# Two-layer modulated backbone with spatial gating, differential attention and latent attention

A Trainium2 kernel in Tile, and a series of changes to it. Each change is traced through the code, then its result is given.

The kernel takes 768 tokens (512 latent, 256 context) through two modulated layers and a final norm, and writes the 512 latent rows. Operands of most products are split into a high part and a low part, and `mm3` adds three `PE` products in PSUM; `ACT`, `DVE` and `POOL` do the splits, norms, softmax and gates. Most weights come by `SP` into two `raw` slots, while the generator `ada_rest` computes the remaining modulation vectors `AD` and `gT` a few steps at a time inside `load_w`. Pools on the left and right sides are opened and released phase by phase, with PSUM divided into two slots each of `mm`, `S` and `tr`. Semaphores come from the tracked reads and writes of each tile, and slots of a tag are passed on in code order.

## The inputs

The reference program's inputs, by name, type and shape:

~~~text
x: float32 [1, 512, 1024]
c: float32 [1, 1024]
ctx: float32 [1, 256, 1024]
c_ctx: float32 [1024]
norm_w: float32 [2, 1024]
ada_w: float32 [2, 1024, 3072]
ada_b: float32 [2, 3072]
even_w_in: float32 [1, 1024, 3584]
a_ws: float32 [1, 8, 128, 128]
a_bs: float32 [1, 8, 128]
a_ln_w: float32 [1, 512]
a_ln_b: float32 [1, 512]
b_lq1: float32 [1, 64]
b_lk1: float32 [1, 64]
b_lq2: float32 [1, 64]
b_lk2: float32 [1, 64]
b_subln_w: float32 [1, 128]
even_w_out: float32 [1, 1024, 1024]
odd_w_in: float32 [1, 1024, 1472]
c_q_norm_w: float32 [1, 256]
c_wq_b: float32 [1, 256, 1536]
c_kv_norm_w: float32 [1, 128]
c_wkv_b: float32 [1, 128, 2048]
odd_w_out: float32 [1, 1024, 1024]
final_w: float32 [1024]
~~~

## The kernel

This version passes the check below.

~~~python
import math
from contextlib import ExitStack
import numpy as np
import concourse.bass as bass
import concourse.tile as tile
from concourse import mybir
from concourse.masks import make_identity
from concourse._compat import with_exitstack
F32 = mybir.dt.float32
F32R = mybir.dt.float32r
AF = mybir.ActivationFunctionType
ALU = mybir.AluOpType
AX = mybir.AxisListType
PSUM = bass.MemoryType.PSUM
P = 128
D = 1024
NL = 512
NC_ = 256
NT = 768
LAM_INIT = 0.8 - 0.6 * math.exp(-0.3 * 0)
ROT = [i ^ 16 for i in range(32)]
KP0 = 4
KP1 = 1
RA = 4
RB = 2
RG = 3
RL = 2
WA = 1
WB = 0
C_SCALE = 192.0 ** -0.5
@with_exitstack
def tile_backbone(ctx: ExitStack, tc: tile.TileContext, a: dict, out: bass.AP):
    nc = tc.nc
    PE, ACT, DVE, POOL, SP = nc.tensor, nc.scalar, nc.vector, nc.gpsimd, nc.sync
    cst = ctx.enter_context(tc.tile_pool(name="cst", bufs=1))
    wp = ctx.enter_context(tc.tile_pool(name="wp", bufs=3))
    sp = ctx.enter_context(tc.tile_pool(name="sp", bufs=2))
    ps_mm = ctx.enter_context(tc.tile_pool(name="ps_mm", bufs=2, space=PSUM))
    ps_s = ctx.enter_context(tc.tile_pool(name="ps_s", bufs=2, space=PSUM))
    ps_t = ctx.enter_context(tc.tile_pool(name="ps_t", bufs=2, space=PSUM))
    n_ = [0]
    def nm(s):
        n_[0] += 1
        return f"{s}_{n_[0]}"
    def pool(name, side):
        return tc.alloc_tile_pool(name=name, bufs=1, side=side, reuse_waits="tile")
    def til(pl, shape, dt, tag, bufs=1):
        return pl.tile(shape, dt, tag=tag, name=nm(tag), bufs=bufs)
    def mm_ps():
        return ps_mm.tile([P, 512], F32, tag="mm", name=nm("mm"))
    def tr_ps():
        return ps_t.tile([P, 512], F32, tag="tr", name=nm("tr"))
    def small(n=8):
        return sp.tile([P, n], F32, tag=f"s{n}", name=nm("s"), bufs=12 if n == 8 else 2)
    def split(src, h, l, scale=None, eng=None):
        if scale is None:
            ACT.activation(h, src, AF.Copy)
            (eng or DVE).tensor_tensor(l, src, h.bitcast(F32), op=ALU.subtract)
        else:
            ACT.activation(h, src, AF.Copy, scale=scale)
            DVE.scalar_tensor_tensor(l, src, scale, h.bitcast(F32), op0=ALU.mult, op1=ALU.subtract)
    def silu2(dst, src):
        ACT.activation(dst, src, AF.Tanh, scale=0.5)
        DVE.scalar_tensor_tensor(dst, dst, 1.0, src, op0=ALU.add, op1=ALU.mult)
    def mm3(ps, lhs, rhs, first, last):
        (lh, ll), (rh, rl) = lhs, rhs
        PE.matmul(ps, lh, rh, start=first, stop=False)
        PE.matmul(ps, lh, rl, start=False, stop=False)
        PE.matmul(ps, ll, rh, start=False, stop=last)
    def const(name, shape):
        t = cst.tile(shape, F32, name=name + "_sb")
        SP.dma_start(t, a[name])
        return t
    cvec = const("cvec", [P, 8, 2])
    p_bg = pool("bg", "left")
    p_xt = pool("xt", "left")
    p_mix = pool("mix", "left")
    p_in = pool("in", "right")
    def load_ada(pl, ch, q, bufs):
        w = til(pl, [P, 4, 512], F32, "ada", bufs)
        SP.dma_start(w, a["ada"][ch, q].rearrange("p (k n) -> p k n", k=4))
        return w
    adaw = [[load_ada(p_in, 0, q, 5) for q in range(2)]]
    adab = const("adab", [P, 2, 6, 4])
    normw = const("normw", [P, 2, 8])
    xq = [til(p_in, [P, 6, 256], F32, "x", 4) for _ in range(4)]
    def load_x(t0, n):
        for j in range(4):
            SP.dma_start(xq[j][:, t0:t0 + n, :], a["x"][j][:, t0:t0 + n, :])
    def load_raw(src):
        raw = wp.tile([P, 1024], F32, tag="raw", name=nm("wr"), bufs=2)
        SP.dma_start(raw, src)
        return raw
    load_x(0, 4)
    wch = a["ew"]
    w0 = load_raw(wch[0])
    adaw.append([load_ada(p_in, 1, q, 5) for q in range(2)])
    load_x(4, 2)
    ident = cst.tile([P, P], F32, name="ident")
    make_identity(nc, ident)
    ones = cst.tile([P, 1], F32, name="ones")
    DVE.memset(ones, 1.0)
    mhalf = cst.tile([P, 32], F32, name="mhalf")
    DVE.memset(mhalf, -0.5)
    def rsqrt(dst, src, n):
        POOL.tensor_tensor(dst, src, mhalf[:, :n], op=ALU.pow)
    csil = cst.tile([P, 8, 2], F32, name="csil")
    ACT.activation(csil, cvec, AF.Silu)
    AD = cst.tile([P, 2, 6, 4, 2], F32, name="AD")
    gT = cst.tile([P, 2, 8, 2], F32, name="gT")
    def shift_of(li, kt, v):
        return AD[:, li, kt // 2, kt % 2, v:v + 1]
    def ada_acc(acc, w, kts, nv, first):
        for i, kt in enumerate(kts):
            for v in range(nv):
                if first and i == 0:
                    DVE.tensor_scalar(acc[:, v, :], w[:, i, :], csil[:, kt, v:v + 1], None, op0=ALU.mult)
                else:
                    DVE.scalar_tensor_tensor(acc[:, v, :], w[:, i, :], csil[:, kt, v:v + 1], acc[:, v, :],
                                             op0=ALU.mult, op1=ALU.add)
    pick = cst.tile([P, 2, 2], F32, name="pick")
    DVE.memset(pick, 0.0)
    for v in range(2):
        DVE.memset(pick[:, v, v:v + 1], 1.0)
    def ada_rows(acc, nv, w=None, kts=()):
        ps = tr_ps()
        for i, kt in enumerate(kts):
            PE.matmul(ps[:2, :], csil[:, kt, :], w[:, i, :], start=i == 0, stop=False)
        for v in range(nv):
            PE.matmul(ps[:2, :], pick[:, v, :], acc[:, v, :], start=v == 0 and not kts, stop=v == nv - 1)
        if len(kts) == KP0:
            DVE.tensor_copy(acc[:2, 0, :], ps[:2, :])
        else:
            ACT.activation(acc[:2, 0, :], ps[:2, :], AF.Copy)
    def ada_cols(li, j, acc, nv):
        r = acc[:2, 0, :]
        ps = tr_ps()
        for b in range(4):
            PE.transpose(ps[:, 2 * b:2 * b + 2], r[:, b * P:(b + 1) * P], ident[:2, :2])
        DVE.tensor_tensor(AD[:, li, j, :, :nv], ps[:, :8].rearrange("p (b v) -> p b v", v=2)[:, :, :nv],
                          adab[:, li, j, :].unsqueeze(2).to_broadcast([P, 4, nv]), op=ALU.add)
        if j < 4:
            DVE.scalar_tensor_tensor(gT[:, li, 2 * j:2 * j + 2, :], AD[:, li, j, 2:4, :], 1.0,
                                     normw[:, li, 2 * j:2 * j + 2].unsqueeze(2).to_broadcast([P, 2, 2]),
                                     op0=ALU.add, op1=ALU.mult)
    def ada_start(j, ws):
        kp = KP0 if j == 0 else KP1
        acc = til(p_in, [P, 2, 512], F32, "acc", 2)
        ada_acc(acc, ws[0][:, kp:, :], range(kp, 4), 2, True)
        ada_acc(acc, ws[1], range(4, 8), 2, kp == 4)
        ada_rows(acc, 2, ws[0], range(kp))
        ada_cols(0, j, acc, 2)
    def ada_chunks():
        for li, j, nv in [(0, 4, 2), (0, 5, 2)] + [(1, j, 2) for j in range(4)] + [(1, 4, 1), (1, 5, 1)]:
            acc = til(p_bg, [P, 2, 512], F32, "acc")
            for kt in range(8):
                w = til(p_bg, [P, 1, 512], F32, "ada", 3)
                SP.dma_start(w, a["ada"][6 * li + j, kt // 4].rearrange("p (k n) -> p k n", k=4)[:, kt % 4:kt % 4 + 1])
                ada_acc(acc, w, (kt,), nv, kt == 0)
                yield
            ada_rows(acc, nv)
            yield
            ada_cols(li, j, acc, nv)
            yield
    ada_rest = ada_chunks()
    rate = [0]
    def behind(n):
        for _ in range(n):
            next(ada_rest, None)
    def gate_rows(g, li, v):
        for j in range(2):
            ps = tr_ps()
            for b in range(4):
                PE.transpose(ps[:, b * P:(b + 1) * P], AD[:, li, 4 + j, b, v:v + 1].to_broadcast([P, P]), ident)
            DVE.tensor_scalar(g[:, j * 512:(j + 1) * 512], ps, 0.5, None, op0=ALU.mult)
    def ssq_quarter(xt, acc, j, t0, n):
        for t in range(t0, t0 + n):
            jk = sp.tile([P, 256], F32, tag="junk", name=nm("junk"))
            ACT.activation(jk, xt[:, t, :], AF.Square, accum_out=acc[:, t * 4 + j:t * 4 + j + 1])
    def rstd_of(acc, t0, n):
        s = small(8)
        DVE.tensor_reduce(s[:, :n], acc[:, t0 * 4:(t0 + n) * 4].rearrange("p (t j) -> p t j", j=4), axis=AX.X, op=ALU.add)
        r = small(8)
        DVE.tensor_scalar(s[:, :n], s[:, :n], 1.0 / D, 1e-6, op0=ALU.mult, op1=ALU.add)
        rsqrt(r[:, :n], s[:, :n], n)
        return r
    def rows_of(pl, r, n):
        rb = til(pl, [P, n * P], F32, f"rb{n}")
        ps = tr_ps()
        for t in range(n):
            PE.transpose(ps[:, t * P:(t + 1) * P], r[:, t:t + 1].to_broadcast([P, P]), ident)
        DVE.tensor_copy(rb, ps[:, :n * P])
        return rb
    def modulate(pl, li, xt, j, rb, xh, xl, v):
        t0, n = ((0, 4), (4, 2))[v]
        cols = slice(t0 * P, (t0 + n) * P)
        for i in range(2):
            kt = 2 * j + i
            ps = tr_ps()
            for t in range(n):
                PE.transpose(ps[:, t * P:(t + 1) * P], xt[:, t0 + t, i * P:(i + 1) * P], ident)
            m = til(pl, [P, NL], F32, "xm", 2)[:, :n * P]
            DVE.scalar_tensor_tensor(m, ps[:, :n * P], gT[:, li, kt, v:v + 1], rb, op0=ALU.mult, op1=ALU.mult)
            ACT.activation(xh[:, i, cols], m, AF.Identity, bias=shift_of(li, kt, v), scale=1.0)
            DVE.scalar_tensor_tensor(xl[:, i, cols], m, shift_of(li, kt, v), xh[:, i, cols].bitcast(F32),
                                     op0=ALU.add, op1=ALU.subtract)
    def load_w(src, pl=None, nb=0, eng=POOL, tags=("wo", "wo")):
        raw = load_raw(src)
        behind(rate[0])
        return split_w(raw, pl, nb, eng, tags)
    def split_w(raw, pl=None, nb=0, eng=POOL, tags=("wo", "wo")):
        if pl is None:
            h, l = (wp.tile([P, 1024], F32R, tag="w" + s, name=nm("w" + s)) for s in "hl")
        else:
            h, l = (til(pl, [P, 1024], F32R, t, nb) for t in tags)
        split(raw, h, l, eng=eng)
        return h, l
    def load_w256(srcs, pl=None, nb=0, eng=POOL):
        return [[x.rearrange("p (k n) -> p k n", k=4) for x in load_w(s, pl, nb, eng)] for s in srcs]
    def proj_tok(XT, w, pairs, evac):
        for p in pairs:
            ps = mm_ps().rearrange("p (i n) -> p i n", i=2)
            for i in range(2):
                t = 2 * p + i
                for kt in range(8):
                    XH, XL = XT[kt // 2]
                    s = (slice(None), kt % 2, slice(t * P, (t + 1) * P))
                    wh, wl = w[kt // 4]
                    mm3(ps[:, i, :], (XH[s], XL[s]), (wh[:, kt % 4, :], wl[:, kt % 4, :]), kt == 0, kt == 7)
            evac(p, ps)
    def proj_feat(XT, w, spans):
        h, l = (x.rearrange("p (k n) -> p k n", k=8) for x in w)
        res = []
        for t0, n in spans:
            ps = mm_ps()
            for kt in range(8):
                XH, XL = XT[kt // 2]
                s = (slice(None), kt % 2, slice(t0, t0 + n))
                mm3(ps[:, :n], (h[:, kt, :], l[:, kt, :]), (XH[s], XL[s]), kt == 0, kt == 7)
            res.append(ps[:, :n])
        return res
    SPANS = ((0, NL), (NL, NC_))
    def rope(pl, raw, dst):
        sh = til(pl, [P, NL], F32, "sh")
        DVE.stream_shuffle(sh, raw, ROT)
        POOL.tensor_tensor(dst, raw, cos, op=ALU.mult)
        POOL.tensor_tensor(sh, sh, sin, op=ALU.mult)
        DVE.tensor_tensor(dst, dst, sh, op=ALU.add)
    def half(r0):
        return slice(r0, r0 + 64)
    def stack_q(pl, q, n):
        qs = til(pl, [P, 2, n], F32R, "qs", 2)
        for m in range(2):
            a_, b_ = half(64 * m), half(64 - 64 * m)
            ACT.activation(qs[a_, m, :], q[a_, :n], AF.Copy)
            DVE.tensor_tensor(qs[b_, m, :], q[a_, :n], qs[a_, m, :].bitcast(F32), op=ALU.subtract)
        return qs
    def softmax_exp(S, e, sm, col, K):
        nmx = small(8)
        v = S if K == NT else S[:, :1, :]
        w = 384 if K == NT else 256
        DVE.tensor_reduce(nmx[:, :1], v[:, :, :w], axis=AX.XY, op=ALU.max, negate=True)
        ACT.activation(e.rearrange("p (c k) -> p c k", k=w), v[:, :, :w], AF.Exp, bias=nmx[:, :1],
                       scale=1.0, accum_out=sm[:, col:col + 1])
    def s_chunks(K):
        return ((0, 0, 384), (1, 384, 384)) if K == NT else ((0, NL, 256),)
    ada_start(0, adaw[0])
    acc = small(24)
    def ssq_vector(j, t):
        jk = til(p_in, [P, 256], F32, "jk", 2)
        DVE.scalar_tensor_tensor(jk, xq[j][:, t, :], 1.0, xq[j][:, t, :], op0=ALU.mult, op1=ALU.mult,
                                 accum_out=acc[:, t * 4 + j:t * 4 + j + 1])
    for j in range(4):
        ssq_quarter(xq[j], acc, j, 0, 3)
        ssq_vector(j, 3)
    rs = [rstd_of(acc, 0, 4)]
    w0 = split_w(w0)
    for j in range(4):
        ssq_quarter(xq[j], acc, j, 4, 1)
        ssq_vector(j, 5)
    rs.append(rstd_of(acc, 4, 2))
    def modulate_in(j, v, xh, xl):
        t0, n = ((0, 4), (4, 2))[v]
        cols = slice(t0 * P, (t0 + n) * P)
        for t in range(n):
            x_ = xq[j][:, t0 + t, :]
            if t % 2 and j == 0:
                DVE.tensor_scalar(x_, x_, rs[v][:, t:t + 1], None, op0=ALU.mult)
            else:
                ACT.activation(x_, x_, AF.Copy, scale=rs[v][:, t:t + 1])
        for i in range(2):
            kt = 2 * j + i
            ps = tr_ps()[:, :n * P]
            for t in range(n):
                PE.transpose(ps[:, t * P:(t + 1) * P], xq[j][:, t0 + t, i * P:(i + 1) * P], ident)
            m = til(p_in, [P, NL], F32, "xm", 2)[:, :n * P]
            g = gT[:, 0, kt, v:v + 1]
            ACT.activation(xh[:, i, cols], ps, AF.Identity, bias=shift_of(0, kt, v), scale=g)
            if j == 0 and v == 0:
                DVE.tensor_scalar(m, ps, g, shift_of(0, kt, v), op0=ALU.mult, op1=ALU.add)
            else:
                ACT.activation(m, ps, AF.Identity, bias=shift_of(0, kt, v), scale=g)
            DVE.tensor_tensor(xl[:, i, cols], m, xh[:, i, cols].bitcast(F32), op=ALU.subtract)
    avb = [mm_ps() for _ in range(2)]
    for _ in range(2):
        S = ps_s.tile([P, 2, 512], F32, tag="S", name=nm("S"))
        avb += [S[:, c, :] for c in range(2)]
    XT = [tuple(til(p_xt, [P, 2, NT], F32R, f"x{s}{j}") for s in "hl") for j in range(4)]
    for j in range(4):
        xh, xl = XT[j]
        for v in range(2):
            modulate_in(j, v, xh, xl)
        wh, wl = (x.rearrange("p (k n) -> p k n", k=2) for x in (load_w(wch[j]) if j else w0))
        if j < 3:
            if j:
                adaw.append([load_ada(p_in, j + 1, q, 5) for q in range(2)])
            ada_start(j + 1, adaw[j + 1])
        for t in range(6):
            for i in range(2):
                s = (slice(None), i, slice(t * P, (t + 1) * P))
                mm3(avb[t], (xh[s], xl[s]), (wh[:, i, :], wl[:, i, :]), j == 0 and i == 0, j == 3 and i == 1)
    p_in.release()
    p_a = pool("pa", "right")
    cos = const("cos", [P, NL])
    sin = const("sin", [P, NL])
    absT = const("absT", [P, 8])
    subw = const("subw", [P, 1])
    lqk = const("lqk", [P, 4, 64])
    lnwb = til(p_a, [P, 2, 512], F32, "lnwb")
    SP.dma_start(lnwb, a["lnwb"])
    DVE.tensor_scalar(subw, subw, 1.0 - LAM_INIT, None, op0=ALU.mult)
    gav = [til(p_a, [P, 512], F32, "gav", 6) for _ in range(6)]
    for t in range(6):
        ACT.activation(gav[t], avb[t], AF.Gelu)
    vnh, vnl = (til(p_a, [P, 6, 512], F32R, "vn" + s) for s in "hl")
    mv = til(p_a, [P, 6, 2], F32, "mv")
    for t in range(6):
        st = small(8)
        DVE.bn_stats(st[:, :6], gav[t])
        DVE.bn_aggr(mv[:, t, :], st[:, :6])
    lrs = small(8)
    lva = small(8)
    DVE.tensor_scalar(lva[:, :6], mv[:, :, 1], 1e-5, None, op0=ALU.add)
    rsqrt(lrs[:, :6], lva[:, :6], 6)
    for t in range(6):
        v = gav[t]
        DVE.tensor_scalar(v, v, mv[:, t, 0:1], lrs[:, t:t + 1], op0=ALU.subtract, op1=ALU.mult)
        DVE.tensor_tensor(v, v, lnwb[:, 0, :], op=ALU.mult)
        DVE.tensor_tensor(v, v, lnwb[:, 1, :], op=ALU.add)
        split(v, vnh[:, t, :], vnl[:, t, :])
    rate[0] = RA
    au = [til(p_mix, [P, 6, 256], F32, "au", 2) for _ in range(2)]
    for b in range(2):
        def ev(p, ps, b=b):
            ACT.activation(au[b][:, 2 * p:2 * p + 2, :], ps, AF.Gelu)
        proj_tok(XT, load_w256(wch[4 + 2 * b:6 + 2 * b], eng=(POOL, DVE)[WA]), range(3), ev)
    wsh, wsl = (x.rearrange("p (g n) -> p g n", g=8) for x in load_w(a["wsT"], p_a, 2, (POOL, DVE)[WA]))
    for g in range(8):
        ps = mm_ps()
        o = ps[:, :384].rearrange("p (t n) -> p t n", t=6)
        s = (slice(None), slice(None), slice(g * 64, (g + 1) * 64))
        mm3(o, (wsh[:, g, :], wsl[:, g, :]), (vnh[s], vnl[s]), True, True)
        u = au[g // 4][:, :, (g % 4) * 64:(g % 4 + 1) * 64]
        DVE.scalar_tensor_tensor(u, o, absT[:, g:g + 1], u,
                                 op0=ALU.add, op1=ALU.mult)
    for b in range(2):
        def ev(p, ps, b=b):
            z = sp.tile([P, 2, 256], F32, tag="z", name=nm("z"))
            ACT.activation(z, ps, AF.Silu)
            POOL.tensor_tensor(au[b][:, 2 * p:2 * p + 2, :], au[b][:, 2 * p:2 * p + 2, :], z, op=ALU.mult)
        proj_tok(XT, load_w256(wch[8 + 2 * b:10 + 2 * b], eng=(POOL, DVE)[WB]), range(3), ev)
    rate[0] = RB
    p_a.release()
    p_b = pool("pb", "right")
    nlam = cst.tile([P, 1], F32, name="nlam")
    lpr = sp.tile([P, 2, 64], F32, tag="junk", name="lpr")
    DVE.tensor_tensor(lpr, lqk[:, 0::2, :], lqk[:, 1::2, :], op=ALU.mult)
    lsum = small(8)
    DVE.tensor_reduce(lsum[:, :2], lpr, axis=AX.X, op=ALU.add)
    ob = []
    def diff_head(h, V):
        qr = til(p_b, [P, NT], F32, "qr", 2)
        raw = til(p_b, [P, NL], F32, "rw")
        pl, pc = proj_feat(XT, load_w(wch[16 + 2 * h]), SPANS)
        evac = ACT.activation(raw, pl, AF.Copy, scale=0.125)
        if h == 0:
            with tc.issue_after(evac.ins):
                ACT.activation(lsum[:, 2:4], lsum[:, :2], AF.Exp)
            DVE.tensor_tensor(nlam, lsum[:, 3:4], lsum[:, 2:3], op=ALU.subtract)
            DVE.tensor_scalar(nlam, nlam, -LAM_INIT, None, op0=ALU.add)
        ACT.activation(qr[:, NL:], pc, AF.Copy, scale=0.125)
        rope(p_b, raw, qr[:, :NL])
        QS = stack_q(p_b, qr, NT)
        kr = til(p_b, [P, NT], F32, "qr", 2)
        raw = til(p_b, [P, NL], F32, "rw")
        pl, pc = proj_feat(XT, load_w(wch[17 + 2 * h]), SPANS)
        ACT.activation(raw, pl, AF.Copy)
        ACT.activation(kr[:, NL:], pc, AF.Copy)
        rope(p_b, raw, kr[:, :NL])
        KS = til(p_b, [P, 2, NT], F32R, "ks", 2)
        KL = til(p_b, [P, NT], F32R, "kl", 2)
        for m in range(2):
            a_, b_ = half(64 * m), half(64 - 64 * m)
            ACT.activation(KS[a_, m, :], kr[a_, :], AF.Copy)
            ACT.activation(KS[b_, m, :], kr[a_, :], AF.Copy)
            DVE.tensor_tensor(KL[a_, :], kr[a_, :], KS[a_, m, :].bitcast(F32), op=ALU.subtract)
        rr = small(8)
        for pair in range(3):
            K = NT if pair < 2 else NC_
            kts = list(range(6)) if pair < 2 else [4, 5]
            es = []
            for i in range(2):
                qt = 2 * pair + i
                e0, e1 = (til(p_b, [P, K], F32, "e", 6) for _ in range(2))
                sm = small(8)
                for m in range(2):
                    S = ps_s.tile([P, 2, 512], F32, tag="S", name=nm("S"))
                    for c, k0, n in s_chunks(K):
                        PE.matmul(S[:, c, :n], QS[:, m, qt * P:(qt + 1) * P], KS[:, m, k0:k0 + n], start=True, stop=False)
                        PE.matmul(S[:, c, :n], QS[half(64 * m), m, qt * P:(qt + 1) * P], KL[half(64 * m), k0:k0 + n],
                                  start=False, stop=True)
                    softmax_exp(S, (e0, e1)[m], sm, m, K)
                DVE.reciprocal(rr[:, qt:qt + 1], sm[:, 0:1])
                w1 = small(8)
                DVE.reciprocal(w1[:, 0:1], sm[:, 1:2])
                DVE.scalar_tensor_tensor(w1[:, 1:2], sm[:, 0:1], nlam, w1[:, 0:1], op0=ALU.mult, op1=ALU.mult)
                DVE.scalar_tensor_tensor(e0, e1, w1[:, 1:2], e0, op0=ALU.mult, op1=ALU.add)
                es.append(e0)
            ah, al = [], []
            for j in range(len(kts) // 2):
                ps = tr_ps()
                for i in range(2):
                    for q in range(2):
                        PE.transpose(ps[:, i * 256 + q * P:i * 256 + (q + 1) * P],
                                     es[q][:, (2 * j + i) * P:(2 * j + i + 1) * P], ident)
                pv = ps.rearrange("p (i n) -> p i n", i=2)
                ah.append(til(p_b, [P, 2, 256], F32R, "ah", 4))
                al.append(til(p_b, [P, 2, 256], F32R, "al", 4))
                split(pv, ah[j], al[j])
            ps = tr_ps()
            for j, kt in enumerate(kts):
                s = (slice(None), kt, slice((h % 2) * P, (h % 2 + 1) * P))
                mm3(ps[:, :256], (V[0][s], V[1][s]), (ah[j // 2][:, j % 2, :], al[j // 2][:, j % 2, :]), j == 0, j == len(kts) - 1)
            ACT.activation(ob[h // 2][:, h % 2, pair * 256:(pair + 1) * 256], ps[:, :256], AF.Copy)
        o = ob[h // 2][:, h % 2, :]
        sq = til(p_b, [P, NT], F32, "e", 6)
        ACT.activation(sq, o, AF.Square)
        ps = tr_ps()
        for t in range(6):
            PE.matmul(ps[:, t:t + 1], sq[:, t * P:(t + 1) * P], ones, start=True, stop=True)
        r = small(8)
        rq = small(8)
        DVE.tensor_tensor(rq[:, :6], rr[:, :6], rr[:, :6], op=ALU.mult)
        DVE.scalar_tensor_tensor(r[:, :6], ps[:, :6], 1.0 / 128, rq[:, :6], op0=ALU.mult, op1=ALU.mult)
        DVE.tensor_scalar(r[:, :6], r[:, :6], 1e-5, None, op0=ALU.add)
        rsqrt(r[:, :6], r[:, :6], 6)
        DVE.tensor_tensor(r[:, :6], r[:, :6], rr[:, :6], op=ALU.mult)
        for t0, n in ((0, 4), (4, 2)):
            ps = tr_ps()
            for t in range(n):
                PE.transpose(ps[:, t * P:(t + 1) * P], r[:, t0 + t:t0 + t + 1].to_broadcast([P, P]), ident)
            s = slice(t0 * P, (t0 + n) * P)
            DVE.scalar_tensor_tensor(o[:, s], o[:, s], subw, ps[:, :n * P], op0=ALU.mult, op1=ALU.mult)
    for hp in range(2):
        V = tuple(til(p_b, [P, 6, 256], F32R, "v", 3) for _ in range(2))
        def ev(p, ps, V=V):
            split(ps, V[0][:, 2 * p:2 * p + 2, :], V[1][:, 2 * p:2 * p + 2, :])
        proj_tok(XT, load_w256(wch[12 + 2 * hp:14 + 2 * hp]), range(3), ev)
        ob.append(til(p_mix, [P, 2, NT], F32, "ob", 2))
        for h in (2 * hp, 2 * hp + 1):
            diff_head(h, V)
    rate[0] = RG
    p_b.release()
    p_res = pool("res", "right")
    p_mt = pool("mt", "right")
    MT = [None] * 4
    xres = []
    for hp in range(2):
        MT[2 + hp] = tuple(til(p_mt, [P, 2, NT], F32R, "mt", 8) for _ in range(2))
        for i in range(2):
            h = 2 * hp + i
            o = ob[hp][:, i, :]
            for (t0, n), ps in zip(SPANS, proj_feat(XT, load_w(wch[24 + h]), SPANS)):
                z = sp.tile([P, 512], F32, tag="z", name=nm("z"))
                silu2(z[:, :n], ps)
                POOL.tensor_tensor(o[:, t0:t0 + n], o[:, t0:t0 + n], z[:, :n], op=ALU.mult)
            split(o, MT[2 + hp][0][:, i, :], MT[2 + hp][1][:, i, :])
    for b in range(2):
        MT[b] = tuple(til(p_mt, [P, 2, NT], F32R, "mt", 8) for _ in range(2))
        for i in range(2):
            for t0, n in ((0, 4), (4, 2)):
                ps = tr_ps()
                for t in range(n):
                    PE.transpose(ps[:, t * P:(t + 1) * P], au[b][:, t0 + t, i * P:(i + 1) * P], ident)
                s = slice(t0 * P, (t0 + n) * P)
                split(ps[:, :n * P], MT[b][0][:, i, s], MT[b][1][:, i, s], scale=2.0)
    for j in range(4):
        t = til(p_res, [P, 6, 256], F32, "xr", 4)
        SP.dma_start(t, a["x"][j])
        xres.append(t)
    acc = small(24)
    p_mix.release()
    p_xt.release()
    p_wo = pool("wo", "right")
    gate0 = [til(p_wo, [P, D], F32, "gate", 2) for _ in range(2)]
    for v in range(2):
        gate_rows(gate0[v], 0, v)
    def even_out(j, w, pairs):
        def ev(p, ps):
            y = sp.tile([P, 2, 256], F32, tag="z", name=nm("y"))
            g = gate0[p // 2][:, j * 256:(j + 1) * 256].unsqueeze(1).to_broadcast([P, 2, 256])
            DVE.tensor_tensor(y, ps, g, op=ALU.mult)
            x_ = xres[j][:, 2 * p:2 * p + 2, :]
            POOL.tensor_tensor(x_, x_, y, op=ALU.add)
            ssq_quarter(xres[j], acc, j, 2 * p, 2)
        proj_tok(MT, w, pairs, ev)
    for j in range(2):
        even_out(j, load_w256(a["ewo"][2 * j:2 * j + 2], eng=DVE), range(3))
    wo = [load_w256(a["ewo"][2 * j:2 * j + 2], p_wo, 8, DVE) for j in (2, 3)]
    for j in (2, 3):
        even_out(j, wo[j - 2], range(2))
    p_xt = pool("xt1", "left")
    p_n = pool("n1", "left")
    XT = [tuple(til(p_xt, [P, 2, NT], F32R, f"x{s}{j}") for s in "hl") for j in range(4)]
    wod = []
    for c in range(4):
        raw = wp.tile([P, 2, 448], F32, tag="raw", name=nm("wr"), bufs=2)
        SP.dma_start(raw, a["owa"][c].rearrange("p (k n) -> p k n", n=448))
        h, l = (wp.tile([P, 2, 448], F32R, tag="w" + s, name=nm("w" + s)) for s in "hl")
        split(raw, h, l, eng=POOL)
        wod.append((h, l))
    for v, (t0, n) in enumerate(((0, 4), (4, 2))):
        if v == 1:
            for j in (2, 3):
                even_out(j, wo[j - 2], range(2, 3))
        rb = rows_of(p_n, rstd_of(acc, t0, n), n)
        for j in range(4):
            modulate(p_n, 1, xres[j], j, rb, *XT[j], v)
    p_n.release()
    p_wo.release()
    p_mt.release()
    p_ol = pool("ol", "right")
    p_r = pool("r1", "left")
    cqw = const("cqw", [P, 2])
    ckw = const("ckw", [P, 1])
    rate[0] = RL
    cr = til(p_r, [P, 6, 448], F32, "cr")
    krt = til(p_r, [P, NT], F32, "krt")
    Vp = tuple(til(p_ol, [P, 6, P], F32R, f"vp{s}") for s in "hl")
    Kp = tuple(til(p_ol, [P, NT], F32R, f"kp{s}") for s in "hl")
    KR = tuple(til(p_ol, [P, NT], F32R, f"kr{s}") for s in "hl")
    CQ = [tuple(til(p_ol, [P, NL], F32R, f"cq{s}{i}") for s in "hl") for i in range(2)]
    def low_rank(t0, n, c0, banks):
        for kt in range(8):
            XH, XL = XT[kt // 2]
            wh, wl = wod[kt // 2]
            for t in range(n):
                s = (slice(None), kt % 2, slice((t0 + t) * P, (t0 + t + 1) * P))
                mm3(banks[t][:, c0:448], (XH[s], XL[s]), (wh[:, kt % 2, c0:], wl[:, kt % 2, c0:]), kt == 0, kt == 7)
        cut = 0 if c0 == 0 else 256
        cq, ckv, kr = cr[:, :, :256], cr[:, :, 256:384], cr[:, :, 384:448]
        st = small(8)
        for t in range(n):
            DVE.tensor_copy(cr[:, t0 + t, cut:], banks[t][:, cut:448])
            jk = sp.tile([P, 256], F32, tag="junk", name=nm("junk"))
            ACT.activation(jk[:, :P], ckv[:, t0 + t, :], AF.Square, accum_out=st[:, t:t + 1])
            if c0 == 0:
                jk = sp.tile([P, 256], F32, tag="junk", name=nm("junk"))
                ACT.activation(jk, cq[:, t, :], AF.Square, accum_out=st[:, n + t:n + t + 1])
        m = 2 * n if c0 == 0 else n
        DVE.tensor_scalar(st[:, :n], st[:, :n], 1.0 / 128, 1e-6, op0=ALU.mult, op1=ALU.add)
        if c0 == 0:
            DVE.tensor_scalar(st[:, n:m], st[:, n:m], 1.0 / 256, 1e-6, op0=ALU.mult, op1=ALU.add)
        rsqrt(st[:, :m], st[:, :m], m)
        for t in range(n):
            DVE.tensor_scalar(ckv[:, t0 + t, :], ckv[:, t0 + t, :], st[:, t:t + 1], None, op0=ALU.mult)
        if c0 == 0:
            for t in range(n):
                DVE.tensor_scalar(cq[:, t, :], cq[:, t, :], st[:, n + t:n + t + 1], C_SCALE, op0=ALU.mult, op1=ALU.mult)
            for i in range(2):
                ps = tr_ps()
                for t in range(4):
                    PE.transpose(ps[:, t * P:(t + 1) * P], cq[:, t, i * P:(i + 1) * P], ident)
                split(ps, CQ[i][0], CQ[i][1], scale=cqw[:, i:i + 1])
        split(ckv[:, t0:t0 + n, :], Vp[0][:, t0:t0 + n, :], Vp[1][:, t0:t0 + n, :])
        s = slice(t0 * P, (t0 + n) * P)
        ps = tr_ps()
        for t in range(n):
            PE.transpose(ps[:, t * P:(t + 1) * P], ckv[:, t0 + t, :], ident)
        split(ps[:, :n * P], Kp[0][:, s], Kp[1][:, s], scale=ckw)
        ps = tr_ps()
        for t in range(n):
            PE.transpose(ps[:64, t * P:(t + 1) * P], kr[:, t0 + t, :], ident)
        ACT.activation(krt[:64, s], ps[:64, :n * P], AF.Copy)
        DVE.tensor_copy(krt[64:, s], ps[:64, :n * P])
        if c0 == 0:
            krr = til(p_r, [P, NL], F32, "krr")
            rope(p_r, krt[:, s], krr)
            split(krr, KR[0][:, s], KR[1][:, s])
        else:
            split(krt[:, s], KR[0][:, s], KR[1][:, s])
    S = [ps_s.tile([P, 2, 512], F32, tag="S", name=nm("S")) for _ in range(2)]
    low_rank(0, 4, 0, [s_[:, c, :] for s_ in S for c in range(2)])
    low_rank(4, 2, 192, [mm_ps(), mm_ps()])
    zT = []
    def head_gates(hs):
        for h in hs:
            if h % 2 == 0:
                zT.append(til(p_ol, [P, 2, NL], F32, "zT", 4))
            w = load_w(a["owz"][h], p_ol, 2, eng=DVE, tags=(("qs", "qs"), ("qn", "qn"))[h]) if h < 2 else load_w(a["owz"][h], eng=DVE)
            (ps,) = proj_feat(XT, w, SPANS[:1])
            silu2(zT[h // 2][:, h % 2, :], ps)
    head_gates(range(2))
    wqT = [til(p_ol, [P, 4, 256], F32, "zT", 4) for _ in range(2)]
    for i in range(2):
        SP.dma_start(wqT[i], a["wqT"][i].rearrange("p (h n) -> p h n", h=4))
    wkT = til(p_ol, [P, 8, P], F32, "zT", 4)
    SP.dma_start(wkT, a["wkT"].rearrange("p (h n) -> p h n", h=8))
    WQ = []
    for i in range(2):
        WQ.append(tuple(til(p_ol, [P, 8, P], F32R, f"wqk{s}{i}") for s in "hl"))
        for hq in range(2):
            ps = mm_ps()
            for k in range(4):
                h = 4 * hq + k
                PE.matmul(ps[:, k * P:(k + 1) * P], wqT[h // 4][:, h % 4, i * P:(i + 1) * P], wkT[:, h, :],
                          start=True, stop=True)
            pv = ps.rearrange("p (k n) -> p k n", k=4)
            split(pv, WQ[i][0][:, 4 * hq:4 * hq + 4, :], WQ[i][1][:, 4 * hq:4 * hq + 4, :])
    p_r.release()
    head_gates(range(2, 6))
    wv = tuple(x.rearrange("p (h n) -> p h n", h=8) for x in load_w(a["wv"], eng=DVE))
    wqr = tuple(x.rearrange("p (k n) -> p k n", k=2) for x in load_w(a["wqr"], eng=DVE))
    def rope_queries(hp):
        ps = mm_ps()
        for i in range(2):
            s = (slice(None), i, slice(hp * P, (hp + 1) * P))
            mm3(ps, (wqr[0][s], wqr[1][s]), CQ[i], i == 0, i == 1)
        raw = til(sp, [P, NL], F32, "z", 2)
        ACT.activation(raw, ps, AF.Copy)
        qrt = til(p_ol, [P, NL], F32, "qr")
        rope(p_ol, raw, qrt)
        return stack_q(p_ol, qrt, NL)
    def latent_queries(h):
        ps = mm_ps()
        for i in range(2):
            mm3(ps, (WQ[i][0][:, h, :], WQ[i][1][:, h, :]), CQ[i], i == 0, i == 1)
        QN = til(p_ol, [P, 2, NL], F32R, "qn", 2)
        split(ps, QN[:, 0, :], QN[:, 1, :])
        return QN
    QRs = [rope_queries(0)]
    QNs = [latent_queries(0)]
    head_gates((6, 7))
    p_xt.release()
    p_mc = pool("mc", "left")
    p_c2 = pool("pc2", "left")
    MC = [tuple(til(p_mc, [P, 2, NL], F32R, "mc", 8) for _ in range(2)) for _ in range(4)]
    for h in range(8):
        m = h % 2
        if m == 0 and h < 6:
            QRs.append(rope_queries(h // 2 + 1))
        if h < 7:
            QNs.append(latent_queries(h + 1))
        QR, QN = QRs[h // 2], QNs[h]
        osp = til(p_c2, [P, 2, NL], F32R, "op", 1)
        for pair in range(2):
            es = []
            for q in range(2):
                qs = slice((2 * pair + q) * P, (2 * pair + q + 1) * P)
                S = ps_s.tile([P, 2, 512], F32, tag="S", name=nm("S"))
                for c, k0, n in s_chunks(NT):
                    ks = slice(k0, k0 + n)
                    o = S[:, c, :n]
                    PE.matmul(o, QR[:, m, qs], KR[0][:, ks], start=True, stop=False)
                    PE.matmul(o, QR[half(64 * m), m, qs], KR[1][half(64 * m), ks], start=False, stop=False)
                    mm3(o, (QN[:, 0, qs], QN[:, 1, qs]), (Kp[0][:, ks], Kp[1][:, ks]), False, True)
                e = til(p_c2, [P, NT], F32, "e", 4)
                sm = small(8)
                softmax_exp(S, e, sm, 0, NT)
                r = small(8)
                DVE.reciprocal(r[:, :1], sm[:, :1])
                ACT.activation(e, e, AF.Copy, scale=r[:, :1])
                es.append(e)
            ah, al = [], []
            for j in range(3):
                ps = tr_ps()
                for i in range(2):
                    for q in range(2):
                        PE.transpose(ps[:, i * 256 + q * P:i * 256 + (q + 1) * P],
                                     es[q][:, (2 * j + i) * P:(2 * j + i + 1) * P], ident)
                pv = ps.rearrange("p (i n) -> p i n", i=2)
                ah.append(til(p_c2, [P, 2, 256], F32R, "ah", 4))
                al.append(til(p_c2, [P, 2, 256], F32R, "al", 4))
                split(pv, ah[j], al[j])
            ps = tr_ps()
            for kt in range(6):
                mm3(ps[:, :256], (Vp[0][:, kt, :], Vp[1][:, kt, :]), (ah[kt // 2][:, kt % 2, :], al[kt // 2][:, kt % 2, :]), kt == 0, kt == 5)
            s = slice(pair * 256, (pair + 1) * 256)
            split(ps[:, :256], osp[:, 0, s], osp[:, 1, s], scale=ckw)
        ps = tr_ps()
        mm3(ps, (wv[0][:, h, :], wv[1][:, h, :]), (osp[:, 0, :], osp[:, 1, :]), True, True)
        y = sp.tile([P, 512], F32, tag="z", name=nm("y"))
        DVE.tensor_tensor(y, ps, zT[h // 2][:, h % 2, :], op=ALU.mult)
        split(y, MC[h // 2][0][:, h % 2, :NL], MC[h // 2][1][:, h % 2, :NL])
    p_c2.release()
    p_ol.release()
    p_wo = pool("wo1", "right")
    gate1, finw = (til(p_wo, [P, D], F32, "gate", 2) for _ in range(2))
    gate_rows(gate1, 1, 0)
    SP.dma_start(finw, a["finw"])
    acc = small(24)
    yt = [til(p_wo, [P, D], F32, "yt", 4) for _ in range(4)]
    def odd_out(j, w, ts):
        c = slice(j * 256, (j + 1) * 256)
        for t in ts:
            ps = mm_ps()[:, :256]
            for h in range(8):
                MH, ML = MC[h // 2]
                s = (slice(None), h % 2, slice(t * P, (t + 1) * P))
                wh, wl = w[h // 4]
                mm3(ps, (MH[s], ML[s]), (wh[:, h % 4, :], wl[:, h % 4, :]), h == 0, h == 7)
            x_ = xres[j][:, t, :]
            y = sp.tile([P, 256], F32, tag="z", name=nm("y"))
            DVE.tensor_tensor(y, ps, gate1[:, c], op=ALU.mult)
            DVE.tensor_tensor(x_, x_, y, op=ALU.add)
            jk = sp.tile([P, 256], F32, tag="junk", name=nm("junk"))
            ACT.activation(jk, x_, AF.Square, accum_out=acc[:, t * 4 + j:t * 4 + j + 1])
            (POOL if j < 2 else DVE).tensor_tensor(yt[t][:, c], x_, finw[:, c], op=ALU.mult)
    odd_out(0, load_w256(a["owo"][0:2]), range(4))
    wo = [load_w256(a["owo"][2 * j:2 * j + 2], p_wo, 12, DVE) for j in range(1, 4)]
    odd_out(1, wo[0], range(4))
    for t in range(4):
        for j in (2, 3):
            odd_out(j, wo[j - 1], (t,))
        rs = rstd_of(acc, t, 1)
        DVE.tensor_scalar(yt[t][:, :640], yt[t][:, :640], rs[:, :1], None, op0=ALU.mult)
        ACT.activation(yt[t][:, 640:], yt[t][:, 640:], AF.Copy, scale=rs[:, :1])
        SP.dma_start(out[t * P:(t + 1) * P, :], yt[t])
    p_wo.release()
    p_mc.release()
    p_res.release()
    p_bg.release()
def _rope_tables():
    inv = np.float32(10000.0) ** (-np.arange(0, 32, 2, dtype=np.float32) / np.float32(32))
    tok = np.arange(NL)
    ang_r = (tok // 64).astype(np.float32)[:, None] * inv[None, :]
    ang_c = (tok % 64).astype(np.float32)[:, None] * inv[None, :]
    ang = np.concatenate([ang_r, ang_r, ang_c, ang_c], axis=-1)
    sign = np.where((np.arange(64) % 32) < 16, -1.0, 1.0).astype(np.float32)
    cos, sin = np.cos(ang).astype(np.float32), np.sin(ang).astype(np.float32) * sign
    return np.ascontiguousarray(np.tile(cos.T, (2, 1))), np.ascontiguousarray(np.tile(sin.T, (2, 1)))
def _chunks(w, cols, nk):
    K, N = w.shape
    v = w.reshape(K // (P * nk), nk, P, N // cols, cols)
    return v.transpose(3, 0, 2, 1, 4).reshape(-1, P, nk * cols)
def _layout(i):
    A = {k: np.asarray(v) for k, v in i.items()}
    r = {}
    x = np.concatenate([A["x"][0], A["ctx"][0]], 0)
    r["x"] = x.reshape(6, P, 4, 256).transpose(2, 1, 0, 3)
    c = np.stack([A["c"][0], A["c_ctx"]], 0)
    r["cvec"] = c.reshape(2, 8, P).transpose(2, 1, 0)
    r["normw"] = A["norm_w"].reshape(2, 8, P).transpose(2, 0, 1)
    ada, adab = [], []
    for li in range(2):
        for j in range(4):
            cols = np.r_[j * 256:(j + 1) * 256, D + j * 256:D + (j + 1) * 256]
            ada.append(_chunks(A["ada_w"][li][:, cols], 512, 4))
            adab.append(A["ada_b"][li][cols])
        for j in range(2):
            cols = slice(2 * D + j * 512, 2 * D + (j + 1) * 512)
            ada.append(_chunks(A["ada_w"][li][:, cols], 512, 4))
            adab.append(A["ada_b"][li][cols])
    r["ada"] = np.stack(ada)
    r["adab"] = np.stack(adab).reshape(2, 6, 4, P).transpose(3, 0, 1, 2)
    r["cos"], r["sin"] = _rope_tables()
    r["absT"] = A["a_bs"][0].T
    r["subw"] = A["b_subln_w"][0][:, None]
    lqk = np.stack([A["b_lq1"][0], A["b_lk1"][0], A["b_lq2"][0], A["b_lk2"][0]])
    r["lqk"] = np.broadcast_to(lqk, (P, 4, 64))
    r["lnwb"] = np.broadcast_to(np.stack([A["a_ln_w"][0], A["a_ln_b"][0]]), (P, 2, 512))
    w = A["even_w_in"][0]
    au, av, az = w[:, :512], w[:, 512:1024], w[:, 1024:1536]
    bq, bk, bv, bz = w[:, 1536:2048], w[:, 2048:2560], w[:, 2560:3072], w[:, 3072:]
    qk = np.stack([_chunks(bq, 128, 8), _chunks(bk, 128, 8)], 1).reshape(8, P, 1024)
    r["ew"] = np.concatenate([_chunks(av, 512, 2), _chunks(au, 256, 4), _chunks(az, 256, 4), _chunks(bv, 256, 4),
                              qk, _chunks(bz, 128, 8)])
    r["wsT"] = A["a_ws"][0].transpose(2, 0, 1).reshape(P, 1024)
    r["ewo"] = _chunks(A["even_w_out"][0], 256, 4)
    o = A["odd_w_in"][0]
    owa = o[:, :448].reshape(8, P, 448).transpose(1, 0, 2)
    r["owa"] = owa.reshape(P, 4, 896).transpose(1, 0, 2)
    r["owz"] = _chunks(o[:, 448:], 128, 8)
    wq = A["c_wq_b"][0].reshape(256, 8, 192)
    r["wqT"] = wq[:, :, :128].transpose(2, 1, 0).reshape(P, 2, 1024).transpose(1, 0, 2)
    r["wqr"] = wq[:, :, 128:].reshape(2, P, 512).transpose(1, 0, 2).reshape(P, 1024)
    wkv = A["c_wkv_b"][0].reshape(128, 8, 256)
    r["wkT"] = wkv[:, :, :128].transpose(2, 1, 0).reshape(P, 1024)
    r["wv"] = wkv[:, :, 128:].reshape(P, 1024)
    r["cqw"] = A["c_q_norm_w"][0].reshape(2, P).T
    r["ckw"] = A["c_kv_norm_w"][0][:, None]
    r["owo"] = _chunks(A["odd_w_out"][0], 256, 4)
    r["finw"] = np.broadcast_to(A["final_w"], (P, D))
    return {k: np.ascontiguousarray(v, dtype=np.float32) for k, v in r.items()}
def kernel(**inputs):
    import concourse.bacc as bacc
    from concourse.bass_utils import run_bass_kernel_spmd
    arrays = _layout(inputs)
    nc = bacc.Bacc("TRN2", target_bir_lowering=False, num_devices=1, dynamic_dma_scratch_size=1024)
    aps = {k: nc.dram_tensor("in_" + k, v.shape, F32, kind="ExternalInput").ap() for k, v in arrays.items()}
    out = nc.dram_tensor("out_dram", (NL, D), F32, kind="ExternalOutput").ap()
    with tile.TileContext(nc) as tc:
        tile_backbone(tc, aps, out)
    r = run_bass_kernel_spmd(nc, [{"in_" + k: v for k, v in arrays.items()}], core_ids=[0])
    return np.asarray(r.results[0]["out_dram"]).reshape(1, NL, D)
~~~

## The check

Each version is built for the chip and then run in the instruction-level simulator with its race detector on. The run must end, and the outputs must be finite and agree with the reference within bounds. A version can fail by a data race (a PSUM bank conflict among them), a semaphore race, a deadlock, NaN or inf, wrong values, a read of memory that it has not written, or a refusal by the build. The simulator fills memory that was never written with NaN and refuses most reads of bytes that still belong to an earlier tile. Tile gives a tile its slot at its first write; tiles of one tag take their slots in the order in which the code first writes them, while other ready work may be reordered; a deadlock over slots is found when the kernel is built.

## Change 1, to the kernel above

~~~diff
--- before.py
+++ after.py
@@ -353,8 +353,8 @@
     for b in range(2):
         def ev(p, ps, b=b):
             ACT.activation(au[b][:, 2 * p:2 * p + 2, :], ps, AF.Gelu)
-        proj_tok(XT, load_w256(wch[4 + 2 * b:6 + 2 * b], eng=(POOL, DVE)[WA]), range(3), ev)
-    wsh, wsl = (x.rearrange("p (g n) -> p g n", g=8) for x in load_w(a["wsT"], p_a, 2, (POOL, DVE)[WA]))
+        proj_tok(XT, load_w256(wch[4 + 2 * b:6 + 2 * b]), range(3), ev)
+    wsh, wsl = (x.rearrange("p (g n) -> p g n", g=8) for x in load_w(a["wsT"], p_a, 2))
     for g in range(8):
         ps = mm_ps()
         o = ps[:, :384].rearrange("p (t n) -> p t n", t=6)
@@ -368,8 +368,8 @@
             z = sp.tile([P, 2, 256], F32, tag="z", name=nm("z"))
             ACT.activation(z, ps, AF.Silu)
             POOL.tensor_tensor(au[b][:, 2 * p:2 * p + 2, :], au[b][:, 2 * p:2 * p + 2, :], z, op=ALU.mult)
-        proj_tok(XT, load_w256(wch[8 + 2 * b:10 + 2 * b], eng=(POOL, DVE)[WB]), range(3), ev)
-    rate[0] = RB
+        proj_tok(XT, load_w256(wch[8 + 2 * b:10 + 2 * b]), range(3), ev)
+    rate[0] = 3
     p_a.release()
     p_b = pool("pb", "right")
     nlam = cst.tile([P, 1], F32, name="nlam")
~~~

The change drops the `eng` arguments, so the low-part subtraction for the `au` and `wsT` weights runs on `POOL` instead of `DVE`, and raises `rate[0]` from 2 to 3 before the `diff_head` phase. Two things are to be checked: whether the extra `ada_rest` steps take and free their `tr`, `acc` and `ada` slots in order, and whether every operand of the `POOL` subtraction lies in SBUF.

`ada_chunks` yields ten times per chunk: eight `kt` steps, one after `ada_rows`, one after `ada_cols`. Eight chunks make 80 steps. Nine `load_w` calls at rate 4 give 36, and the twelve of the `hp` loop at rate 3 give 36 more. The `wch[24 + h]` loads reach step 80 in their third call, and `next(ada_rest, None)` does nothing after that. `behind` runs inside `load_w`, where the caller has no open `tr` bank, and each step's own `ps` is read out before its `yield`. The single `acc` slot is last read by the transposes in `ada_cols`, ahead of the next chunk's first write, and each `ada` tile is read in its own step. Every slot wait therefore points at earlier code.

The `POOL` subtraction reads `raw` and `h` and writes `l`. These come from `wp` and `p_a`, opened without `space=PSUM`, so they lie in SBUF. The Trainium skill's page "PSUM — Partial Sum Buffer" bars GpSimd from PSUM. `h` is written by `ACT` first, a tracked dependency.

Verdict: it passes the check.

Result: the version passed the check.

## Change 2, to the kernel above

~~~diff
--- before.py
+++ after.py
@@ -493,7 +493,7 @@
                 for t in range(n):
                     PE.transpose(ps[:, t * P:(t + 1) * P], au[b][:, t0 + t, i * P:(i + 1) * P], ident)
                 s = slice(t0 * P, (t0 + n) * P)
-                split(ps[:, :n * P], MT[b][0][:, i, s], MT[b][1][:, i, s], scale=2.0)
+                split(ps[:, :n * P], MT[b][0][:, i, s], MT[b][1][:, i, s])
     for j in range(4):
         t = til(p_res, [P, 6, 256], F32, "xr", 4)
         SP.dma_start(t, a["x"][j])
@@ -543,7 +543,6 @@
     p_r = pool("r1", "left")
     cqw = const("cqw", [P, 2])
     ckw = const("ckw", [P, 1])
-    rate[0] = RL
     cr = til(p_r, [P, 6, 448], F32, "cr")
     krt = til(p_r, [P, NT], F32, "krt")
     Vp = tuple(til(p_ol, [P, 6, P], F32R, f"vp{s}") for s in "hl")
@@ -609,7 +608,7 @@
                 zT.append(til(p_ol, [P, 2, NL], F32, "zT", 4))
             w = load_w(a["owz"][h], p_ol, 2, eng=DVE, tags=(("qs", "qs"), ("qn", "qn"))[h]) if h < 2 else load_w(a["owz"][h], eng=DVE)
             (ps,) = proj_feat(XT, w, SPANS[:1])
-            silu2(zT[h // 2][:, h % 2, :], ps)
+            ACT.activation(zT[h // 2][:, h % 2, :], ps, AF.Silu)
     head_gates(range(2))
     wqT = [til(p_ol, [P, 4, 256], F32, "zT", 4) for _ in range(2)]
     for i in range(2):
~~~

The change removes `scale=2.0` from the `au` split into `MT`, computes `zT` with `AF.Silu` instead of `silu2`, and leaves `rate[0]` at `RG`. Two things are to be checked: whether `MT[0]` and `MT[1]` carry the factor that the 0.5 in `gate_rows` assumes for `gate0`, and whether `zT` carries the factor that the same 0.5 assumes for `gate1`.

`gate_rows` ends in `DVE.tensor_scalar(g[:, j * 512:(j + 1) * 512], ps, 0.5, None, op0=ALU.mult)`, so `gate0` holds half of its `AD` values. `MT[2]` and `MT[3]` come from `o` times `silu2`, which is (tanh(x/2) + 1)·x, or twice the SiLU, so there the half cancels. `au` is a `Gelu` times the spatial term times `AF.Silu`, with factor 1. Without `scale=2.0`, `split` only copies and subtracts, so `MT[0]` and `MT[1]` keep factor 1, and `even_out` adds half of their contribution to every `xres` tile.

`gate1` is made by the same function and is halved too. `zT` now holds the SiLU once, `y` is `ps` times `zT`, and `MC` carries that into `odd_out`, so the whole second update is halved as well. The untouched `rate[0]` plays no part: `ada_rest` ends after 80 steps, in the third `ewo` load. The final `rstd_of` scales a whole row and cannot restore a sum in which only some terms were halved. `out` is wrong.

Verdict: it gives wrong values.

Result: the version gave wrong values.

~~~text
output 0 (1, 512, 1024): relative error 3.578e-01 (under 2e-2 is asked for); farthest at (0, 484, 763): -89.54743194580078 for 1.0504435300827026
~~~

## Change 3, on top of change 1

~~~diff
--- before.py
+++ after.py
@@ -19,14 +19,7 @@
 NT = 768
 LAM_INIT = 0.8 - 0.6 * math.exp(-0.3 * 0)
 ROT = [i ^ 16 for i in range(32)]
-KP0 = 4
-KP1 = 1
-RA = 4
-RB = 2
-RG = 3
-RL = 2
-WA = 1
-WB = 0
+KP0, KP1 = 4,2
 C_SCALE = 192.0 ** -0.5
 @with_exitstack
 def tile_backbone(ctx: ExitStack, tc: tile.TileContext, a: dict, out: bass.AP):
@@ -122,18 +115,17 @@
     DVE.memset(pick, 0.0)
     for v in range(2):
         DVE.memset(pick[:, v, v:v + 1], 1.0)
-    def ada_rows(acc, nv, w=None, kts=()):
+    def ada_finish(pl, li, j, acc, nv, w=None, kts=()):
         ps = tr_ps()
         for i, kt in enumerate(kts):
             PE.matmul(ps[:2, :], csil[:, kt, :], w[:, i, :], start=i == 0, stop=False)
         for v in range(nv):
             PE.matmul(ps[:2, :], pick[:, v, :], acc[:, v, :], start=v == 0 and not kts, stop=v == nv - 1)
-        if len(kts) == KP0:
-            DVE.tensor_copy(acc[:2, 0, :], ps[:2, :])
+        r = sp.tile([P, 512], F32, tag="z", name=nm("adar"))[:2, :]
+        if kts and j == 0:
+            DVE.tensor_copy(r, ps[:2, :])
         else:
-            ACT.activation(acc[:2, 0, :], ps[:2, :], AF.Copy)
-    def ada_cols(li, j, acc, nv):
-        r = acc[:2, 0, :]
+            ACT.activation(r, ps[:2, :], AF.Copy)
         ps = tr_ps()
         for b in range(4):
             PE.transpose(ps[:, 2 * b:2 * b + 2], r[:, b * P:(b + 1) * P], ident[:2, :2])
@@ -147,9 +139,8 @@
         kp = KP0 if j == 0 else KP1
         acc = til(p_in, [P, 2, 512], F32, "acc", 2)
         ada_acc(acc, ws[0][:, kp:, :], range(kp, 4), 2, True)
-        ada_acc(acc, ws[1], range(4, 8), 2, kp == 4)
-        ada_rows(acc, 2, ws[0], range(kp))
-        ada_cols(0, j, acc, 2)
+        ada_acc(acc, ws[1], range(4, 8), 2, False)
+        ada_finish(p_in, 0, j, acc, 2, ws[0], range(kp))
     def ada_chunks():
         for li, j, nv in [(0, 4, 2), (0, 5, 2)] + [(1, j, 2) for j in range(4)] + [(1, 4, 1), (1, 5, 1)]:
             acc = til(p_bg, [P, 2, 512], F32, "acc")
@@ -158,9 +149,7 @@
                 SP.dma_start(w, a["ada"][6 * li + j, kt // 4].rearrange("p (k n) -> p k n", k=4)[:, kt % 4:kt % 4 + 1])
                 ada_acc(acc, w, (kt,), nv, kt == 0)
                 yield
-            ada_rows(acc, nv)
-            yield
-            ada_cols(li, j, acc, nv)
+            ada_finish(p_bg, li, j, acc, nv)
             yield
     ada_rest = ada_chunks()
     rate = [0]
@@ -348,7 +337,7 @@
         DVE.tensor_tensor(v, v, lnwb[:, 0, :], op=ALU.mult)
         DVE.tensor_tensor(v, v, lnwb[:, 1, :], op=ALU.add)
         split(v, vnh[:, t, :], vnl[:, t, :])
-    rate[0] = RA
+    rate[0] = 3
     au = [til(p_mix, [P, 6, 256], F32, "au", 2) for _ in range(2)]
     for b in range(2):
         def ev(p, ps, b=b):
@@ -469,7 +458,7 @@
         ob.append(til(p_mix, [P, 2, NT], F32, "ob", 2))
         for h in (2 * hp, 2 * hp + 1):
             diff_head(h, V)
-    rate[0] = RG
+    rate[0] = 3
     p_b.release()
     p_res = pool("res", "right")
     p_mt = pool("mt", "right")
@@ -543,7 +532,7 @@
     p_r = pool("r1", "left")
     cqw = const("cqw", [P, 2])
     ckw = const("ckw", [P, 1])
-    rate[0] = RL
+    rate[0] = 2
     cr = til(p_r, [P, 6, 448], F32, "cr")
     krt = til(p_r, [P, NT], F32, "krt")
     Vp = tuple(til(p_ol, [P, 6, P], F32R, f"vp{s}") for s in "hl")
~~~

The change merges `ada_rows` and `ada_cols` into `ada_finish` with its rows in a `z` tile, sets `KP1` to 2, passes `False` as `first` for `ws[1]`, and makes rates literal. Two things are to be checked: whether `acc` is written before `ada_acc` first reads it for every `j`, and whether the `z` slots are taken and freed in an order that completes.

`ada_start(0, adaw[0])` is the first caller, with `kp` equal to `KP0`, which is 4. Its tile is `til(p_in, [P, 2, 512], F32, "acc", 2)`, and no memset touches it. The first `ada_acc` gets `range(4, 4)`, so its loop body never runs and its `True` has no effect. The second gets `range(4, 8)` with `False`. At `i` 0, `v` 0 the test `if first and i == 0` fails, and `DVE.scalar_tensor_tensor` takes `acc[:, v, :]` as its last input. No instruction has written those 512 columns. For `j` 1 to 3, `kp` is 2, and `range(2, 4)` writes both `v` first; `ada_chunks` passes `kt == 0`. Only the first tile fails.

The `z` rows in `ada_finish` are written by one copy and read by four transposes in the same call. No caller holds a `z` tile open there, so the two slots pass on in code order. The `acc` read comes before any `z` tile is written. On a chip, whatever those bytes held would be added into the modulation, so the fault is real there too.

Verdict: it reads memory that it has not written, or goes out of bounds.

Result: the version read memory that it had not written, or went out of bounds.

~~~text
RuntimeError: Attempt to read data for sbuf tensor acc_10_130 (id: 25) accessed memory that's uninitialized
~~~

## Change 4, to the kernel above

~~~diff
--- before.py
+++ after.py
@@ -348,7 +348,7 @@
         DVE.tensor_tensor(v, v, lnwb[:, 0, :], op=ALU.mult)
         DVE.tensor_tensor(v, v, lnwb[:, 1, :], op=ALU.add)
         split(v, vnh[:, t, :], vnl[:, t, :])
-    rate[0] = RA
+    rate[0] = 3
     au = [til(p_mix, [P, 6, 256], F32, "au", 2) for _ in range(2)]
     for b in range(2):
         def ev(p, ps, b=b):
~~~

The change sets `rate[0]` to 3 instead of `RA`, which is 4, for the weight loads from `au` through `az`, so fewer `ada_rest` steps run there. Two things are to be checked: whether `ada_rest` has written every `AD` and `gT` entry before `gate_rows` and `modulate` read it, and whether the steps moved later find their `tr`, `acc` and `ada` slots free in order.

`ada_chunks` has eight chunks of ten steps, 80 in all. The nine loads at rate 3 give 27, the twelve of the `hp` loop at rate 2 bring 51, and the four `wch[24 + h]` loads at rate 3 bring 63. `gate_rows(gate0[v], 0, v)` needs the first two chunks, steps 1 to 20, and stands after step 63. `modulate` with `li` 1 needs chunks three to six, steps 21 to 60. `gate1` needs the last two, and eight `ewo` loads at rate 3 reach step 80 in the sixth. All these writes precede their reads in code, so the tracked dependencies order them.

Steps 64 to 80 now run inside the `ewo` loads. `behind` is called there before `proj_tok`, and the `tr` banks of `gate_rows` have their `DVE` readers earlier in code. `ada_rows` and `ada_cols` each take one `tr` bank and read it out before yielding. The one `acc` slot ends at the transposes in `ada_cols`, before the next chunk writes. Each of the three `ada` slots is read in its own step. `p_bg` stays open to the end, so every wait is met.

Verdict: it passes the check.

Result: the version passed the check.
